# A change to a kernel

A Trainium2 kernel in raw Bass. Each change is traced through the code before it is run; then its result is given, and at the end why.

## The inputs

From the reference program:

~~~python
D_MODEL = 1024
BATCH = 1
SEQ = 1024
DEPTH = 2
DEC_BATCH = 8
DEC_SEQ = 4
PAST_LEN = 4096
PAGE_SIZE = 128
N_HEADS = 8
HEAD_DIM = 64
N_KV_HEADS = 2
GROUP = N_HEADS // N_KV_HEADS
ATTN_W = N_HEADS * HEAD_DIM
KV_W = N_KV_HEADS * HEAD_DIM
CONV_W = D_MODEL - ATTN_W
CONV_K = 3
WINDOW = 128
BLOCK = 128
W_BUF = min(WINDOW, PAST_LEN)
ROPE_THETA = 10000.0
PLE_DIM = 256
EPS = 1e-6
SCALE = HEAD_DIM ** -0.5
NEG = -1e30
IN_W = 2 * ATTN_W + 2 * KV_W + 4 * CONV_W
SPLITS = (ATTN_W, ATTN_W + KV_W, ATTN_W + 2 * KV_W, 2 * ATTN_W + 2 * KV_W,
          2 * ATTN_W + 2 * KV_W + CONV_W, 2 * ATTN_W + 2 * KV_W + 2 * CONV_W,
          2 * ATTN_W + 2 * KV_W + 3 * CONV_W)
kernel_name = "hymba_swa_sink_shortconv_ple_step"
_drawn_inputs = setup_inputs
def setup_inputs(seed: int = 0) -> dict:
    key = jax.random.key(seed)
    ks = jax.random.split(key, 18)
    f32 = jnp.float32
    n = lambda k, s, sc: jax.random.normal(k, s, f32) * sc
    return {
        "x_prompt": n(ks[0], (BATCH, SEQ, D_MODEL), 1.0),
        "x_sample": n(ks[1], (DEC_BATCH, DEC_SEQ, D_MODEL), 1.0),
        "cache_k": n(ks[2], (DEPTH, DEC_BATCH, W_BUF, N_KV_HEADS, HEAD_DIM), 1.0),
        "cache_v": n(ks[3], (DEPTH, DEC_BATCH, W_BUF, N_KV_HEADS, HEAD_DIM), 1.0),
        "state_conv": n(ks[4], (DEPTH, DEC_BATCH, CONV_K - 1, CONV_W), 1.0),
        "p_prompt": n(ks[5], (DEPTH, BATCH, SEQ, PLE_DIM), 1.0),
        "p_sample": n(ks[6], (DEPTH, DEC_BATCH, DEC_SEQ, PLE_DIM), 1.0),
        "g_norm": 1.0 + n(ks[7], (DEPTH, D_MODEL), 0.05),
        "w_in": n(ks[8], (DEPTH, D_MODEL, IN_W), D_MODEL ** -0.5),
        "sinks": n(ks[9], (DEPTH, N_HEADS), 0.5),
        "conv_w": n(ks[10], (DEPTH, CONV_K, CONV_W), CONV_K ** -0.5),
        "w_out": n(ks[11], (DEPTH, D_MODEL, D_MODEL), D_MODEL ** -0.5),
        "w_pg": n(ks[12], (DEPTH, D_MODEL, D_MODEL), D_MODEL ** -0.5),
        "w_pp": n(ks[13], (DEPTH, PLE_DIM, D_MODEL), PLE_DIM ** -0.5),
        "g_final": 1.0 + n(ks[14], (D_MODEL,), 0.05),
    }
def setup_inputs(seed=0):
    import zlib
    import numpy as np
    out = dict(_drawn_inputs(seed))
    spreads = {}
    factors = {'sinks': 8.0}
    for name, (base, spread) in spreads.items():
        noise = np.random.default_rng([zlib.crc32(name.encode()), seed]).standard_normal(out[name].shape)
        drawn = base * np.exp(spread * noise) if base else spread * noise
        out[name] = __import__('jax').numpy.asarray(drawn.astype(out[name].dtype))
    for name, factor in factors.items():
        out[name] = (out[name] * factor).astype(out[name].dtype)
    return out
~~~

## The kernel

This version passes the check below. Parts that the changes do not touch are left out, as marked.

~~~python
from contextlib import ExitStack
import concourse.bass as bass
from concourse import mybir
F32 = mybir.dt.float32
F32R = mybir.dt.float32r
U32 = mybir.dt.uint32
ALU = mybir.AluOpType
ACT = mybir.ActivationFunctionType
AX = mybir.AxisListType
P = 128
NEG = -1e30
EPS = 1e-6
def hybrid_trunk(nc, x_prompt, x_sample, cache_k, cache_v, state_conv, p_prompt, p_sample, g_norm, w_in,
                 sinks, conv_w, w_out, w_pg, w_pp, g_final, rope_cos, rope_sin, decode_mask,
                 y_prompt, y_sample, new_k_prompt, new_v_prompt, new_conv_prompt,
                 new_k_sample, new_v_sample, new_conv_sample):
    DEPTH, D = g_norm.shape
    SEQ = x_prompt.shape[1]
    DB, DS, _ = x_sample.shape
    NS = DB * DS
    T = SEQ + NS
    KT = D // P
    NCH = 3
    CH = T // NCH
    NB = SEQ // P
    PLE = p_prompt.shape[3]
    KP = PLE // P
    HD = cache_k.shape[4]
    H = sinks.shape[1]
    G = H // 2
    WB = cache_k.shape[2]
    CW = conv_w.shape[2]
    SCALE = float(HD) ** -0.5
    AW = H * HD
    LASTB = T - P
    assert T == NCH * CH and CH <= 512 and KT == 8 and HD == 64 and WB == P and G == 4 and CW == 4 * P
    C_Q, C_K, C_V = 0, AW, AW + P
    C_GA = AW + 2 * P
    C_BG, C_CG, C_HC, C_GC = (C_GA + AW + i * CW for i in range(4))
    A_TILES = [("k", 0, C_K)] + [("q", t, C_Q) for t in range(4)] + [("v", 0, C_V)]
# ... lines 41 to 43 left out
    NA = len(A_TILES)
    A_SLOTS, B_SLOTS = NCH * NA, NCH * KT
    GROUPS = A_SLOTS + B_SLOTS + 2 * B_SLOTS
    FT = NA + 2 * KT
    R_TURN, KC_TURN, SC_TURN, QPACK, V_TURN = (6, 3), 9, 10, 17, 19
    PV_AT = 4
    LAST_U = 2 * NB - 1
    def moved_by(slot):
        return [u for u in range(2 * NB) if start_of(u) + (6 if u == LAST_U else 7) == slot]
    R_TABLES, ROPES = 8, (9, 10, 11, 13, 16)
    X_FIRST, X_INSIDE = 5, {0: {2: 5, 5: 6}, 1: {2: 7, 4: 8}}
    X_SQUARES = {0: (NB, 3), 2: (4,), 3: (5,), 4: (6,), 5: (7,)}
    ROOT = (5, 2)
    D0, AT0 = 20, 26
    TAILS = 70
    NU = 2 * NB + 2
    P_LOADS, P_TURNS = (1, 4, 6), (2, 4, 6)
    def start_of(u):
        return AT0 + 12 * u // 5
    def at_slot(slot, **after):
        return [u for u in range(2 * NB) for d in after.values() if start_of(u) + d == slot]
    def decode_at(slot, d):
        return [g for g in range(2) if D0 + 3 * g + d == slot]
    def count(l, u):
        return l * NU + 2 + u
    def owned(l, c):
        return l * (2 * NB + 1) + 1 + 2 * min(NB, -(-(c + 1) * CH // P))
    def loads_of(w):
        f = w % FT
        if f < NA:
            return 2 if A_TILES[f][0] in ("q", "ga") else 1
        return 3 if f < NA + KT else 2
    def loaded_count(w):
        return 16 * sum(loads_of(i) for i in range(w % 2, w + 1, 2))
    def last_group(w):
        l, f = divmod(w, FT)
        if f < NA + KT:
            return l * GROUPS + NCH * f + NCH - 1
        return l * GROUPS + A_SLOTS + B_SLOTS + 2 * (NCH * (f - NA - KT) + NCH) - 1
    def uses(bank, g):
        return (g + 3 - bank) // 4
    def gates(l, kind, j, c):
        return l * B_SLOTS + (0 if kind == "gc" else 4 * NCH) + NCH * j + c + 1
    def exps(l, u):
        return l * (10 * NB + 4) + 4 + 5 * (u + 1)
    NSQ = B_SLOTS - NCH
    r_row = nc.dram_tensor("r_row", [DEPTH, T], F32, kind="Internal").ap()
    NTAIL = 5 + 2 * DS
    CONSTS = 16 * (1 + DEPTH * 4)
    with ExitStack() as ctx:
        at = [nc.sbuf_base + (-nc.sbuf_base) % 32]
        def place(name, shape, dtype, offset=None):
            n = 4
            for s in shape[1:]:
                n *= s
            if offset is None:
                offset = at[0]
                at[0] += n + (-n) % 32
            return nc.alloc_sbuf_tensor_at(name, shape, dtype, offset=offset), offset
        act, raw, rot, qps, vsa, kcT, vc, pw = [], [], [], [], [], [], [], []
# ... lines 104 to 161 left out
        ot = ptcp[:, 1, :]
        def v_of(m, b, g):
            half = vsa[m] if b < NB // 2 else vsb
            return half[:, b % (NB // 2), g, :, :].rearrange("p h d -> p (h d)")
        ytmp = yc[:, 0:T].rearrange("p (c n) -> p c n", c=NCH)
        pn = ptcp[:].rearrange("p a n -> p (a n)").rearrange("p (b n) -> p b n", b=4)
        def psum(name, shape):
            return ctx.enter_context(nc.psum_tensor(name, shape, F32))
        ring = psum("ring", [P, 4, 512])
        aux = psum("aux", [P, 4, 512])
        pS = aux[:, 0:2, :].rearrange("p a n -> p (a n)")
        pT1 = aux[:, 2, :]
        pO = aux[:, 3, :]
# ... lines 175 to 177 left out
        PARTS = ((0, 6), (6, NB + 1))
        Y_CUTS = (0, 3 * P, 6 * P, T)
        HALF = D // 2
        Y_OF = (((0, 0), (2, 0), (4, 1), (7, 0), (7, 1), (8, 1)),
                ((1, 0), (3, 0), (4, 0), (5, 0), (5, 1), (6, 0), (6, 1), (8, 0)))
        Y_OUT = ((0, 0), (1, 0), (2, 0), (3, 0), (4, 0), (4, 1), (5, 0), (5, 1),
                 (6, 0), (7, 0), (6, 1), (7, 1))
        Y_AT = (0, 3, 0, 3, 0, 1, 2, 0, 3)
        Y_INSIDE = {3: 2, 4: 3}
        LAST = [(6, 0), (6, 1), (7, 0), (7, 1), (6, 2), (7, 2)]
        def c_order(l):
            order = [(s // NCH, s % NCH) for s in range(B_SLOTS)]
            return order if l < DEPTH - 1 else order[:-len(LAST)] + LAST
        def added(l, f, c):
            return l * NSQ + [x for x in c_order(l) if x[0]].index((f, c)) + 1
        def c_cols(l, c):
            return slice(Y_CUTS[c], Y_CUTS[c + 1]) if l == DEPTH - 1 else slice(c * CH, (c + 1) * CH)
        def c_pair(l, pair, s, n):
            return pair[l == DEPTH - 1][:, s % 2, 0:n]
        def y_slots(part):
            return B_SLOTS - len(LAST) + LAST.index((KT - 1, part + 1)) + 1
        def y_part(b):
            return [p for p, (a, z) in enumerate(PARTS) if a <= b < z][0]
        def y_of(b):
            return ynat[:, b, :] if b < PARTS[0][1] else xnat[:, b, :]
        def y_half(b, h):
            return slice(0, D) if b < 4 else slice(h * HALF, (h + 1) * HALF)
        def y_stored(b, h=None):
            h = (b >= 4) if h is None else h
            e = [(b, h) in own for own in Y_OF].index(True)
            return y_ready[e], Y_OF[e].index((b, h)) + 1
# ... lines 209 to 219 left out
        S = {n: ctx.enter_context(nc.semaphore(n)) for n in names}
# ... lines 221 to 225 left out
        x_in = [ctx.enter_context(nc.semaphore(f"x_in{b}")) for b in range(NB + 1)]
        group_done, w_hi, w_lo, w_used, w_scaled = (S[n] for n in ("group_done", "w_hi", "w_lo", "w_used", "w_scaled"))
        def cols(c):
            return slice(c * CH, (c + 1) * CH)
        def xblock(b):
            return (b * P, P) if b < NB else (SEQ, NS)
        block = ctx.enter_context(nc.Block())
        @block.sync
        def _(sp):
            for l in range(DEPTH):
                for f in range(FT):
# ... lines 237 to 260 left out
                    if f < NA:
                        kind, j, c0 = A_TILES[f]
                        src = w_in[l].rearrange("(k p) n -> p k n", p=P)
                        if kind in ("q", "ga"):
                            for i in range(2):
                                c = c0 + (j + 4 * i) * HD
                                sp.dma_start(stage[:, s, 0:KT, i * HD:(i + 1) * HD],
                                             src[:, :, c:c + HD]).then_inc(loaded[s], 16)
                        else:
                            c = c0 + j * P
                            sp.dma_start(stage[:, s, 0:KT, :], src[:, :, c:c + P]).then_inc(loaded[s], 16)
                    elif f < NA + KT:
                        c = (f - NA) * P
                        for i in range(2):
                            sp.dma_start(stage[i * HD:(i + 1) * HD, s, 0:4, :],
                                         w_out[l, i * 4 * HD:(i + 1) * 4 * HD, c:c + P]
                                         .rearrange("(t p) n -> p t n", p=HD)).then_inc(loaded[s], 16)
                        sp.dma_start(stage[:, s, 4:8, :], w_out[l, AW:D, c:c + P]
                                     .rearrange("(t p) n -> p t n", p=P)).then_inc(loaded[s], 16)
# ... lines 280 to 310 left out
                    if f - NA in P_LOADS:
                        i = P_LOADS.index(f - NA)
                        if i == 0:
                            sp.wait_ge(S["tail_out"], 16 * NTAIL * (l + 1))
                            sp.wait_ge(S["o_taken"], (2 * NB + 1) * (l + 1))
                            sp.wait_ge(S["pv_done"], NU * (l + 1))
                        else:
                            sp.wait_ge(S["p_turned2"], 3 * l + i)
# ... lines 319 to 324 left out
            for b, h in Y_OUT:
                sp.wait_ge(*y_stored(b, h))
                part = y_half(b, h)
                sp.dma_start(y_prompt[0, b * P:(b + 1) * P, part], y_of(b)[:, part]).then_inc(S["y_out"], 16)
            sp.wait_ge(S["y_out"], 16 * (len(Y_OUT) + 1))
            sp.wait_ge(S["cache_out"], 16 * 2 * DEPTH)
            sp.wait_ge(S["tail_out"], 16 * NTAIL * DEPTH)
        @block.gpsimd
        def _(pool):
# ... lines 334 to 344 left out
            def mask(l, u):
                n = 3 * (l * (2 * NB - 2) + u - 2)
                halves = pw[1 - l % 2]
                cur, prev = dict(compare_op=ALU.is_ge, channel_multiplier=-1), dict(compare_op=ALU.is_gt, channel_multiplier=1)
                for part, ready in enumerate((S["ph_done"], S["pl_done"])):
                    own = slice(4 * part, 4 * part + 4)
                    pool.wait_ge(ready, l * 2 * NB + u + 1)
                    pool.affine_select(out=halves[:, 0, own], in_=halves[:, 1, own], fill=0.0, base=0,
                                       pattern=[[0, 4], [1, P]], **cur).then_inc(S["masked"], 1)
                pool.wait_ge(S["masked"], n + 2)
                pool.affine_select(out=halves[:, 1], in_=halves[:, 1], fill=0.0, base=0,
                                   pattern=[[0, 8], [-1, P]], **prev).then_inc(S["masked"], 1)
            def masks(l, f, slots):
                for slot in slots:
                    for u in at_slot(NCH * (f - 2) + slot, low=5):
                        if u >= 2:
                            mask(l, u)
            for l in range(DEPTH):
                for f in range(FT):
                    w = l * FT + f
                    s, n = w % 2, KT if f < NA + KT else KT + KP
                    pool.wait_ge(loaded[s], loaded_count(w))
                    if f < NA:
                        for k in range(0, n, 2):
                            part = stage[:, s, k:k + 2, :]
                            scaled = nc.gpsimd.tensor_tensor(part, part, gT[:, l, k:k + 2].rearrange("p (k a) -> p k a", a=1)
                                                             .to_broadcast([P, 2, P]), ALU.mult)
                        scaled.then_inc(w_scaled, 1)
                    masks(l, f, (1, 2, 3))
                    pool.wait_ge(w_hi, w + 1)
                    for k in range(0, n, 2):
                        rest = nc.gpsimd.tensor_tensor(ws[:, s, 1, k:k + 2, :], stage[:, s, k:k + 2, :],
                                                       ws[:, s, 0, k:k + 2, :].bitcast(F32), ALU.subtract)
                    rest.then_inc(w_lo, 1)
        @block.tensor
        def _(pe):
            def group(g, w, x, tiles, cs, waits=None, inside=None):
                out = ring[:, g % 4, 0:cs.stop - cs.start]
                if g >= 4:
                    pe.wait_ge(free[g % 4], g // 4)
                n = len(tiles)
                for i, (kw, kx) in enumerate(tiles):
                    if inside and i in inside:
                        inside[i]()
                    if waits:
                        pe.wait_ge(*waits(i))
                    for wp, xp in ((0, 0), (0, 1), (1, 0)):
                        mm = nc.tensor.matmul(out, ws[:, w % 2, wp, kw, :], x[:, xp, kx, cs],
                                              start=(i == 0 and wp == 0 and xp == 0), stop=(i == n - 1 and wp == 1))
                mm.then_inc(group_done, 1)
            def scores(l, u):
                b, g = u // 2, u % 2
                n = l * 2 * NB + u + 1
                pe.wait_ge(S["scores_taken"], count(l, u))
                pe.wait_ge(S["qk_hi"], 3 * n)
                pe.wait_ge(S["qk_lo"], 3 * n)
                keys = slice(0, P if b == 0 else 2 * P)
                for t in range(G):
                    for part in range(2):
                        mm = nc.tensor.matmul(pS4[:, t, keys], qst[:, g, t, :], kst[:, g, part, keys],
                                              start=(part == 0), stop=(part == 1))
                mm.then_inc(S["scores_done"], 1)
            def turn(l, u):
                pe.wait_ge(S["probs_ready"], count(l, u) + 1)
                pe.wait_ge(S["pl_done"], l * 2 * NB + u)
                for t in range(4):
                    mm = nc.tensor.transpose(pT1[:, t * P:(t + 1) * P], combs[u % 2][:, t, :], ident[:])
                mm.then_inc(S["p_turned"], 1)
            def pv(l, u):
                b, g = u // 2, u % 2
                m = 1 - l % 2
                n = 3 * (l * (2 * NB - 2) + u - 2)
                pe.wait_ge(S["o_taken"], l * (2 * NB + 1) + 1 + u)
                for which in range(1 if b == 0 else 2):
                    for part in range(2):
                        if b == 0:
                            pe.wait_ge(S["pl_done"], l * 2 * NB + u + 1)
                        else:
                            pe.wait_ge(S["masked"], n + (3 if which else part + 1))
                        mm = nc.tensor.matmul(pO, v_of(m, b - which, g),
                                              pw[m][:, which, 4 * part:4 * part + 4, :].rearrange("p a n -> p (a n)"),
                                              start=(which == 0 and part == 0), stop=(part == 1 and which == (b > 0)))
                mm.then_inc(S["pv_done"], 1)
            def decode_cache(l):
                mx = 1 - l % 2
                pe.wait_ge(S["q_packed"], l + 1)
                pe.wait_ge(S["kc_taken"], l + 1)
                pe.wait_ge(S["v_taken"], 2 * (l + 1))
                pe.wait_ge(S["v_lo"], 2 * (l + 1))
                n = 2 * G * DS
                for i in range(DB):
                    mm = nc.tensor.matmul(pS[:, i * n:(i + 1) * n], kcT[mx][:, i, :],
                                          qps[mx][:, :, i].rearrange("p g a b -> p g (a b)"), start=True, stop=True)
                mm.then_inc(S["dcache_done"], 1)
            def decode_scores(l, g):
                rows = slice(g * HD, (g + 1) * HD)
                pe.wait_ge(S["dcache_taken"], 2 * l + g + 1)
                nc.tensor.transpose(pS[:, 512:512 + P], skt, ident[:])
                mm = nc.tensor.matmul(pS[:, 512 + P:512 + P + NS],
                                      qps[1 - l % 2][rows, g].rearrange("p b a c -> p (b a c)"),
                                      kT[rows, SEQ:T], start=True, stop=True)
                mm.then_inc(S["scores_done"], 1)
            def decode_turn(l, g):
                pe.wait_ge(S["probs_ready"], l * NU + g + 1)
                pe.wait_ge(S["pt_taken"], 4 * l + 2 * g)
                pe.wait_ge(S["pl_done"], l * 2 * NB)
                flat = comb[:].rearrange("p a n -> p (a n)")
                nc.tensor.transpose(pT1[:, 0:P], flat[:, 0:P], ident[:])
                mm = nc.tensor.transpose(pT1[0:NS, P:2 * P], flat[:, P:P + NS], ident[:])
                mm.then_inc(S["p_turned"], 1)
            def decode_pv(l, g):
                rows = slice(g * HD, (g + 1) * HD)
                pe.wait_ge(S["pt_taken"], 4 * l + 2 * (g + 1))
                pe.wait_ge(S["o_taken"], l * (2 * NB + 1))
                pe.wait_ge(S["sc_taken"], l + 1)
                pe.wait_ge(S["vc_in"], 16 * (l + 1))
                nc.tensor.matmul(pO[rows, 0:P], vsmp[0:NS, rows], ptcp[0:NS, 1, 0:P], start=True, stop=False,
                                 skip_group_check=True)
                for i in range(DB):
                    r = slice(i * G * DS, (i + 1) * G * DS)
                    mm = nc.tensor.matmul(pO[rows, r], vc[1 - l % 2][:, i, rows], ptcp[:, 0, r], start=False,
                                          stop=(i == DB - 1), skip_group_check=True)
                mm.then_inc(S["pv_done"], 1)
            def column_sum(col, x, b):
                t0 = b * P if b < NB else LASTB
                return nc.tensor.matmul(pT1[:, col + b:col + b + 1], x[:, t0:t0 + P], ones[:, 0:1], start=True, stop=True)
            def square_sum(b, ready):
                pe.wait_ge(S["acc_done"], ready)
                return column_sum(0, acc, b)
            def turn_y(b):
# ... lines 475 to 482 left out
                for k in range(KT):
                    mm = nc.tensor.transpose(y_turns[Y_AT[b]][:, k * P:(k + 1) * P], xfin[:, k, t0:t0 + P], ident[:])
                    if k % 4 == 3:
                        mm.then_inc(S["y_turned"], 1)
            def turn_r(l):
                pe.wait_ge(S["r_ready"], l + 1)
                nc.tensor.transpose(pO[0:NB + 1, 0:P], nr[:, 5, :], ident[:]).then_inc(S["r_turned"], 1)
            def turn_x(b):
                n = xblock(b)[1]
                pe.wait_ge(x_in[b], 16)
                if b >= 3:
                    pe.wait_ge(S["x_lo"], b - 2)
                for k in range(KT):
                    mm = nc.tensor.transpose(x_turns[b % 3][:, k // 4, (k % 4) * P:(k % 4) * P + n],
                                             xnat[P - n:P, b, k * P:(k + 1) * P], ident[P - n:P, P - n:P])
                mm.then_inc(S["x_turned"], 1)
            def idle_turns(out, n):
                for _ in range(n):
                    nc.tensor.transpose(out, ident[:], ident[:])
            pe.wait_ge(const_made, 5)
            idle_turns(aux[:, 3, 0:P], 10)
            pe.wait_ge(S["g_in"], 16)
            rows = DEPTH * KT
            nc.tensor.transpose(ring[:, 1, 0:rows], vlast[0:rows, :], ident[0:rows, 0:rows]).then_inc(S["g_turned"], 1)
            idle_turns(aux[:, 3, 0:P], 8)
            for l in range(DEPTH):
# ... lines 509 to 511 left out
                for f in range(NA):
                    w = l * FT + f
                    for c in range(NCH):
                        s = NCH * f + c
                        inside = None
                        if l == 0 and f == 0:
                            for b in range(X_FIRST if c == 0 else 0):
                                turn_x(b)
                            pe.wait_ge(S["x_lo"], 3 * c + 3)
                            inside = {i: (lambda b=b: turn_x(b)) for i, b in X_INSIDE.get(c, {}).items()}
                        if l and f == 0 and c == 1:
                            inside = {b: (lambda b=b: square_sum(b, l * NSQ)) for b in range(KT)}
                        for u in at_slot(s, product=7):
# ... lines 525 to 527 left out
                        waits = None
                        if l and f == 0:
                            waits = lambda i, c=c: (S["out_split"], (l - 1) * B_SLOTS + NCH * i + c + 1)
                        group(g0 + s, w, xa, [(k, k) for k in range(KT)], cols(c), waits, inside)
                        if s == 1 and l:
                            square_sum(NB, l * NSQ).then_inc(S["ss_done"], 1)
                        if s == R_TURN[min(l, 1)]:
                            turn_r(l)
                        if s == KC_TURN:
                            pe.wait_ge(S["kc_in"], 16 * (l + 1))
                            for b in range(DB):
                                mm = nc.tensor.transpose(pS[:, b * P:(b + 1) * P], kside[:, b, :], ident[:])
                            mm.then_inc(S["kc_turned"], 1)
                        if s == SC_TURN:
                            pe.wait_ge(S["sc_in"], 16 * (l + 1))
                            pe.wait_ge(S["r_rows"], l + 1)
                            for j in range(4):
                                mm = nc.tensor.transpose(pO[:, j * 2 * DB:(j + 1) * 2 * DB], comb[0:2 * DB, j, :],
                                                         ident[0:2 * DB, 0:2 * DB])
                            mm.then_inc(S["sc_turned"], 1)
                        if s == V_TURN:
# ... lines 549 to 552 left out
                            for b in range(NB):
                                nc.tensor.transpose(pS[:, b * P:(b + 1) * P], vraw[:, b * P:(b + 1) * P], ident[:])
                            mm = nc.tensor.transpose(pO[0:NS, 0:P], vraw[:, SEQ:T], ident[:])
                            mm.then_inc(S["v_turned"], 1)
                        for g in decode_at(s, 4):
# ... lines 558 to 571 left out
                        if s == TAILS:
                            pe.wait_ge(S["tail_ready"], 4 * (l + 1))
                            pe.wait_ge(S["scores_taken"], (2 * NB + 2) * (l + 1))
                            for j in range(4):
                                nc.tensor.transpose(pS[0:2 + NS, j * P:(j + 1) * P], utail[:, j, :], ident[:])
                            nc.tensor.transpose(pS[:, 512:512 + P], kT[:, SEQ - P:SEQ], ident[:])
                            mm = nc.tensor.transpose(pS[0:NS, 640:640 + P], kT[:, SEQ:T], ident[:])
                            mm.then_inc(S["tail_turned"], 1)
                g0 += A_SLOTS
# ... lines 581 to 603 left out
                for s, (f, c) in enumerate(c_order(l)):
# ... lines 605 to 618 left out
                    if l == DEPTH - 1 and s == B_SLOTS - 2:
                        inside = {KT - 1: lambda: square_sum(0, added(DEPTH - 1, KT - 1, 1))}
                    if l == DEPTH - 1 and s == B_SLOTS - 1:
                        pe.wait_ge(S["mean_done"], DEPTH + 1)
                        turn_y(1)
                        inside = {i: (lambda b=b: turn_y(b)) for i, b in Y_INSIDE.items()}
                    group(g0 + 2 * s + (not end), w, xa, [(k, k) for k in range(KT)], cc, waits, inside)
                    if end:
                        group(g0 + 2 * s + 1, w, pT, [(KT + k, k) for k in range(KP)], cc)
                    if l == DEPTH - 1 and s == B_SLOTS - 2:
                        for b in range(1, PARTS[0][1]):
                            mm = square_sum(b, added(l, KT - 1, 1))
# ... lines 631 to 643 left out
        def _(sc):
            def split_weights(w):
                f = w % FT
                n = KT if f < NA + KT else KT + KP
                if f < NA:
                    sc.wait_ge(w_scaled, (w // FT) * NA + f + 1)
                else:
                    sc.wait_ge(loaded[w % 2], loaded_count(w))
                if w >= 2:
                    sc.wait_ge(group_done, last_group(w - 2) + 1)
                    sc.wait_ge(w_lo, w - 1)
                nc.scalar.activation(ws[:, w % 2, 0, 0:n, :], stage[:, w % 2, 0:n, :], ACT.Copy).then_inc(w_hi, 1)
            def bank(g, n=CH):
                sc.wait_ge(group_done, g + 1)
                return ring[:, g % 4, 0:n]
            def high(dst, s, ready):
                sc.wait_ge(*ready)
                nc.scalar.activation(dst, tmp[:, s % 2, :], ACT.Copy).then_inc(S["hi_out"], 1)
            sc.dma_start(vlast[0:DEPTH * KT, :], g_norm.rearrange("l (k p) -> (l k) p", p=P)).then_inc(S["g_in"], 16)
            sc.wait_ge(const_made, 5)
            nc.scalar.activation(nr[:, 1, 0:1], ones[:, 0:1], ACT.Sqrt)
            sc.wait_ge(S["g_turned"], 1)
            nc.scalar.activation(gT[:, 0:DEPTH, :].rearrange("p l k -> p (l k)"), ring[:, 1, 0:DEPTH * KT], ACT.Copy)\
              .then_inc(S["g_ready"], 1)
            squared = [0]
            def square_x(b):
                r0 = P - xblock(b)[1]
                squared[0] += 1
                if squared[0] > 1:
                    sc.wait_ge(S["x_sq"], squared[0] - 1)
                nc.scalar.activation(diag[r0:P, 0:KT, :].rearrange("p a n -> p (a n)"), xnat[r0:P, b, :], ACT.Square,
                                     accum_out=nr[r0:P, 6, b:b + 1]).then_inc(S["x_sq"], 1)
            for b in range(NB + 1):
                t0, n = xblock(b)
                sc.wait_ge(S["x_turned"], b + 1)
                src = x_turns[b % 3].rearrange("p a (k n) -> p (a k) n", n=P)[:, :, 0:n]
                nc.scalar.activation(act[0][:, 0, :, t0:t0 + n], src, ACT.Copy).then_inc(S["x_hi"], 1)
                for i in {4: (0,), 5: (1,), 6: (2,)}.get(b, ()):
                    square_x(i)
                if b == 7:
                    split_weights(1)
            def y_root(part):
                bs = slice(*PARTS[part])
                sc.wait_ge(S["mean_done"], DEPTH + 1 + part)
                nc.scalar.activation(nr[:, 1, bs], nr[:, 0, bs], ACT.Sqrt).then_inc(S["root_done"], 1)
            def y_evict(b, h=0):
                part = y_half(b, h)
                sc.wait_ge(S["y_turned"], 2 * b + (part.stop // HALF))
                sc.wait_ge(S["r_done"], 1 + y_part(b))
                nc.scalar.activation(y_of(b)[:, part], y_turns[Y_AT[b]][:, part], ACT.Copy, scale=nr[:, 5, b:b + 1])\
                  .then_inc(y_ready[1], 1)
            sums = 0
            for l in range(DEPTH):
# ... lines 697 to 699 left out
                for s in range(A_SLOTS):
# ... lines 701 to 704 left out
                    freed = (free[g % 4], uses(g % 4, g + 1))
                    if c == 0 and w >= 1:
                        split_weights(w + 1)
                    for u in at_slot(s, exps=1):
                        sc.wait_ge(S["negm_done"], 2 * (count(l, u) + 1))
                        cb = combs[u % 2]
                        for t in range(4):
# ... lines 712 to 714 left out
                    for u in at_slot(s, split=-3):
                        b, gg = u // 2, u % 2
                        own, other = slice(gg * HD, (gg + 1) * HD), slice((1 - gg) * HD, (2 - gg) * HD)
                        if u < 2:
                            sc.wait_ge(S["roped"], 5 * (l + 1))
                        else:
                            sc.wait_ge(S["scores_done"], count(l, u - 2) + 1)
                        tok = slice(b * P, (b + 1) * P)
                        key = slice(b % 2 * P, (b % 2 + 1) * P)
                        nc.scalar.activation(qst[own, gg, :, :], raw[m][own, :, tok], ACT.Copy).then_inc(S["qk_hi"], 1)
                        nc.scalar.activation(kst[own, gg, 0, key], kT[own, tok], ACT.Copy).then_inc(S["qk_hi"], 1)
                        nc.scalar.activation(kst[other, gg, 0, key], kT[own, tok], ACT.Copy).then_inc(S["qk_hi"], 1)
                    if s and A_TILES[(s - 1) // NCH][0] == "ga":
                        sums += 1
                        high(mx[:, 0, A_TILES[(s - 1) // NCH][1], cols((s - 1) % NCH)], s, (S["sum_ready"], sums))
                    if l == 0:
                        for b in X_SQUARES.get(s, ()):
                            square_x(b)
                    if s == ROOT[min(l, 1)]:
                        sc.wait_ge(S["mean_done"], l + 1)
                        nc.scalar.activation(nr[:, 1, :], nr[:, 0, :], ACT.Sqrt).then_inc(S["root_done"], 1)
                    if kind in ("k", "q"):
                        dst = kT[:, cols(c)] if kind == "k" else raw[m][:, j, cols(c)]
                        nc.scalar.activation(dst, bank(g), ACT.Copy).then_inc(free[g % 4], 1)
                    if s == R_TURN[min(l, 1)]:
                        rows = vlast[0:NB + 1, :]
                        sc.wait_ge(S["r_turned"], l + 1)
                        if l:
                            sc.wait_ge(S["tail_out"], 16 * NTAIL * l)
                        nc.scalar.activation(rows, pO[0:NB + 1, 0:P], ACT.Copy).then_inc(S["r_rows"], 1)
                        sc.wait_ge(S["r_rows"], l + 1)
                        sc.dma_start(r_row[l, 0:SEQ].rearrange("(b p) -> b p", p=P), rows[0:NB, :]).then_inc(S["r_out"], 16)
                        sc.dma_start(r_row[l:l + 1, SEQ:T], rows[NB:NB + 1, P - NS:P]).then_inc(S["r_out"], 16)
                        sc.wait_ge(S["r_out"], 32 * (l + 1))
                        sc.dma_start(rb[:], r_row[l:l + 1, :].to_broadcast([P, T])).then_inc(S["rb_done"], 16)
                    if s == V_TURN:
                        sc.wait_ge(S["v_turned"], l + 1)
                        src = pS.rearrange("p (b g d) -> p b g d", g=2, d=HD)
                        nc.scalar.activation(vsa[m][:, :, :, 0, :], src[:, 0:NB // 2], ACT.Copy).then_inc(S["v_hi"], 1)
                        nc.scalar.activation(vsb[:, :, :, 0, :], src[:, NB // 2:NB], ACT.Copy).then_inc(S["v_hi"], 1)
                        nc.scalar.activation(vlast[:], pS[:, (NB - 1) * P:NB * P], ACT.Copy).then_inc(S["v_taken"], 1)
                        nc.scalar.activation(vsmp[0:NS, :], pO[0:NS, 0:P], ACT.Copy).then_inc(S["v_taken"], 1)
                    if s == KC_TURN:
                        sc.wait_ge(S["kc_turned"], l + 1)
                        nc.scalar.activation(kcT[m][:], pS.rearrange("p (b n) -> p b n", n=P), ACT.Copy)\
                          .then_inc(S["kc_taken"], 1)
                    if s == SC_TURN:
                        sc.wait_ge(S["sc_turned"], l + 1)
                        nc.scalar.activation(scT[:], pO[:, 0:8 * DB].rearrange("p (j n) -> p j n", j=4), ACT.Copy)\
                          .then_inc(S["sc_taken"], 1)
                    if 1 <= f < 6 and c == 0:
                        i = f - 1
                        for h in range(g - NCH, g):
                            sc.wait_ge(free[h % 4], uses(h % 4, h + 1))
                        src = kT[:] if i == 0 else raw[m][:, i - 1, :]
                        for a in range(4):
                            o = a ^ 1
                            dst = rot[m][32 * a:32 * a + 32, :] if i == 0 else rotq[m][32 * a:32 * a + 32, i - 1, :]
                            sc.dma_start(dst, src[32 * o:32 * o + 32, :]).then_inc(rot_in[i], 16)
                    for u in at_slot(s, norm=2):
                        sc.wait_ge(S["inverse_ready"], l * 2 * NB + u + 1)
                        for t in range(4):
                            scaled = nc.scalar.activation(combs[u % 2][:, t, :], combs[u % 2][:, t, :], ACT.Copy,
                                                          scale=st[:, 6, t:t + 1])
                        scaled.then_inc(S["probs_ready"], 1)
                    if kind in ("gc", "ga"):
                        sc.wait_ge(*freed)
                        nc.scalar.activation(gate[:, s % 2, :], gate[:, s % 2, :], ACT.Silu).then_inc(S["gate_out"], 1)
                    for gg in decode_at(s, 4):
                        if gg == 1:
                            sc.wait_ge(S["pv_done"], l * NU + 2)
                            nc.scalar.activation(raw[m][:, :, SEQ:T].rearrange("p h (b s) -> p b h s", s=DS),
                                                 pO[:, 0:P].rearrange("p (b h s) -> p b h s", h=G, s=DS), ACT.Copy)\
                              .then_inc(S["o_taken"], 1)
                    for u in moved_by(s):
                        gg = u % 2
                        own, other = slice(gg * HD, (gg + 1) * HD), slice((1 - gg) * HD, (2 - gg) * HD)
                        sc.wait_ge(S["pv_done"], count(l, u) + 1)
                        nc.scalar.activation(ot[own, :], pO[other, :], ACT.Copy).then_inc(S["o_shifted"], 1)
                    for u in at_slot(s, turn=4):
                        sc.wait_ge(S["p_turned"], count(l, u) + 1)
                        sc.wait_ge(S["pv_done"], count(l, u))
                        dst = pw[m][:, 0 if u < 2 else 1, 0:4, :].rearrange("p a n -> p (a n)")
                        nc.scalar.activation(dst, pT1, ACT.Copy).then_inc(S["ph_done"], 1)
                    for u in at_slot(s, cur=0):
                        b = u // 2
                        sc.wait_ge(S["scores_done"], count(l, u) + 1)
                        nc.scalar.activation(combs[u % 2], pS4[:, :, b % 2 * P:(b % 2 + 1) * P], ACT.Copy).then_inc(S["cur_taken"], 1)
                    for gg in decode_at(s, 1):
                        sc.wait_ge(S["negm_done"], 2 * (l * NU + gg + 1))
                        flat = comb[:].rearrange("p a n -> p (a n)")[:, 0:P + NS]
                        nc.scalar.activation(flat, flat, ACT.Exp, bias=st[:, 1, 0:1], scale=SCALE,
                                             accum_out=st[:, 4, 0:1]).then_inc(S["exp_done"], 1)
                        nc.scalar.activation(st[:, 3, 0:1], st[:, 2, 0:1], ACT.Exp).then_inc(S["exp_done"], 1)
                    for gg in decode_at(s, 0):
                        sc.wait_ge(S["dcache_done"], l + 1)
                        src = pS[:, 0:2 * P].rearrange("p (b g n) -> p g b n", g=2, n=G * DS)[:, gg]
                        nc.scalar.activation(skt.rearrange("p (b n) -> p b n", n=G * DS), src, ACT.Copy)\
                          .then_inc(S["dcache_taken"], 1)
                    if kind == "bg":
                        high(mx[:, 0, 4 + j, cols(c)], s, freed)
                    if s == TAILS:
                        sc.wait_ge(S["tail_turned"], l + 1)
                        ctail = comb[:].rearrange("p a n -> p (a n)")[0:2 + NS, :]
                        nc.scalar.activation(ctail, pS[0:2 + NS, 0:512], ACT.Copy).then_inc(S["tail_taken"], 1)
                        nc.scalar.activation(ptcp[:, 0, 0:P], pS[:, 512:512 + P], ACT.Copy).then_inc(S["tail_taken"], 1)
                        nc.scalar.activation(ptcp[0:NS, 0, P:2 * P], pS[0:NS, 640:640 + P], ACT.Copy)\
                          .then_inc(S["tail_taken"], 1)
                sums += 1
                high(mx[:, 0, 3, cols(NCH - 1)], A_SLOTS, (S["sum_ready"], sums))
                g0 += A_SLOTS
                for s in range(B_SLOTS):
                    f, c = s // NCH, s % NCH
                    if c == 0:
                        split_weights(l * FT + NA + f + 1)
                    sums += 1
                    high(xa[:, 0, f, cols(c)], s, (S["sum_ready"], sums))
                    if c == 0 and f in P_TURNS:
                        i = P_TURNS.index(f)
                        sc.wait_ge(S["p_turned2"], 3 * l + i + 1)
                        t0, n = (i * 512, 512) if i < 2 else (SEQ, NS)
                        if i == 0:
                            sc.wait_ge(S["tail_out"], 16 * NTAIL * (l + 1))
                        nc.scalar.activation(pT[:, 0, :, t0:t0 + n], pS.rearrange("p (k n) -> p k n", k=KP)[:, :, 0:n],
                                             ACT.Copy).then_inc(S["p_hi"], 1)
                g0 += B_SLOTS
                for s, (f, c) in enumerate(c_order(l)):
                    w = l * FT + NA + KT + f
                    if c == 0 and w + 1 < DEPTH * FT:
                        split_weights(w + 1)
                    end = s > 0
                    g = g0 + 2 * s + (not end)
                    cc = c_cols(l, c)
                    n = cc.stop - cc.start
                    if l == DEPTH - 1 and s == B_SLOTS - 1:
                        y_evict(1)
                        nc.scalar.activation(nr[:, 6, 1:2], ones[:, 0:1], ACT.Sigmoid)
# ... lines 852 to 856 left out
                    nc.scalar.activation(c_pair(l, gates_of, s, n), src, ACT.Sigmoid).then_inc(free[g % 4], 1)
                    if l == DEPTH - 1 and s == B_SLOTS - 2:
                        y_root(0)
                    if l == DEPTH - 1 and s == B_SLOTS - 1:
                        nc.scalar.activation(nr[:, 6, 0:1], ones[:, 0:1], ACT.Sqrt)
                    if l < DEPTH - 1:
# ... lines 863 to 865 left out
                    else:
# ... lines 867 to 869 left out
                        last = xfin[:, f, cc]
                    if l == DEPTH - 1 and s == B_SLOTS - 1:
                        sc.wait_ge(S["sq_out"], (l + 1) * B_SLOTS)
                    else:
# ... lines 874 to 876 left out
                    if l == DEPTH - 1:
                        if s == 0:
                            sc.wait_ge(S["gf_in"], 16)
                        nc.scalar.activation(last, last, ACT.Copy, scale=gT[:, DEPTH, f:f + 1]).then_inc(S["y_scaled"], 1)
            y_evict(5, 0)
            y_root(1)
# ... lines 883 to 889 left out
        def _(ve):
            V = nc.vector
            steps = [0]
            def link(ins):
                steps[0] += 1
                ins.then_inc(S["dve_step"], 1)
                ve.wait_ge(S["dve_step"], steps[0])
            def mean(n, sums, bs=slice(0, NB + 1)):
                V.tensor_scalar(nr[:, 0, bs], sums, 1.0 / D, EPS, ALU.mult, ALU.add).then_inc(S["mean_done"], 1)
            def norm_scale(n, bs=slice(0, NB + 1)):
                ve.wait_ge(S["root_done"], n + 1)
                link(V.reciprocal(nr[:, 2, bs], nr[:, 1, bs]))
                link(V.tensor_tensor(nr[:, 3, bs], nr[:, 2, bs], nr[:, 2, bs], ALU.mult))
                link(V.scalar_tensor_tensor(nr[:, 4, bs], nr[:, 3, bs], -0.5, nr[:, 0, bs], ALU.mult, ALU.mult))
                last = V.scalar_tensor_tensor(nr[:, 5, bs], nr[:, 4, bs], 1.5, nr[:, 2, bs], ALU.add, ALU.mult)
                if n < DEPTH:
                    last.then_inc(S["r_ready"], 1)
                else:
                    last.then_inc(S["r_done"], 1)
                    ve.wait_ge(S["r_done"], n - DEPTH + 1)
            def bank(g, n=CH):
                ve.wait_ge(group_done, g + 1)
                return ring[:, g % 4, 0:n]
            highs = [0]
            def low(x, t, c, s, done):
                dst, hi = x[:, 1, t, cols(c)], x[:, 0, t, cols(c)]
                highs[0] += 1
                ve.wait_ge(S["hi_out"], highs[0])
                V.tensor_tensor(dst, tmp[:, s % 2, :], hi.bitcast(F32), ALU.subtract).then_inc(done, 1)
# ... lines 919 to 927 left out
            def add_squares(l, s):
                f, c = c_order(l)[s]
                cc = c_cols(l, c)
                ve.wait_ge(S["sq_out"], l * B_SLOTS + s + 1)
                if f == 0:
                    return
                if f >= 2:
                    ve.wait_ge(S["acc_done"], added(l, f - 1, c))
                V.tensor_tensor(acc[:, cc], acc[:, cc], yc[:, cc], ALU.add).then_inc(S["acc_done"], 1)
            def scale_y(b, h=0):
                part = y_half(b, h)
                ve.wait_ge(S["y_turned"], 2 * b + (part.stop // HALF))
                V.tensor_scalar(y_of(b)[:, part], y_turns[Y_AT[b]][:, part], nr[:, 5, b:b + 1], None, ALU.mult)\
                 .then_inc(y_ready[0], 1)
            def y_norm(part):
                bs = slice(*PARTS[part])
                ve.wait_ge(S["ss_done"], DEPTH + part)
                mean(DEPTH + part, pT1[:, bs], bs)
                norm_scale(DEPTH + part, bs)
            for l in range(DEPTH):
# ... lines 948 to 983 left out
                def divide(l, u):
                    ve.wait_ge(S["exp_done"], exps(l, u))
                    link(V.tensor_tensor(st[:, 5, :], st[:, 4, :], st[:, 3, :], ALU.add))
                    ve.wait_ge(S["probs_ready"], count(l, u))
                    V.reciprocal(st[:, 6, :], st[:, 5, :]).then_inc(S["inverse_ready"], 1)
                def decode_divide(l, g):
                    flat = comb[:].rearrange("p a n -> p (a n)")[:, 0:P + NS]
                    ve.wait_ge(S["exp_done"], exps(l, -1) - 2 + 2 * g)
                    link(V.tensor_tensor(st[:, 5, 0:1], st[:, 4, 0:1], st[:, 3, 0:1], ALU.add))
                    link(V.reciprocal(st[:, 6, 0:1], st[:, 5, 0:1]))
                    V.tensor_scalar(flat, flat, st[:, 6, 0:1], None, ALU.mult).then_inc(S["probs_ready"], 1)
                def scores_of(l, u):
                    b, gg = u // 2, u % 2
                    U = count(l, u)
# ... lines 998 to 1009 left out
                def decode_scores_of(l, gg):
                    U = l * NU + gg
                    flat = comb[:].rearrange("p a n -> p (a n)")[:, 0:P + NS]
                    ve.wait_ge(S["scores_done"], U + 1)
                    V.tensor_tensor(flat, pS[:, 512:512 + P + NS], dmask[:, 0:P + NS], ALU.add).then_inc(S["scores_taken"], 1)
                    ve.wait_ge(S["scores_taken"], U + 1)
                    link(V.tensor_reduce(st[:, 0, 0:1], flat, AX.X, ALU.max))
                    V.scalar_tensor_tensor(st[:, 1, 0:1], st[:, 0, 0:1], -SCALE, nsink[:, l, H + gg:H + gg + 1],
                                           ALU.mult, ALU.min).then_inc(S["negm_done"], 1)
                    ve.wait_ge(S["negm_done"], 2 * U + 1)
                    V.tensor_tensor(st[:, 2, 0:1], st[:, 1, 0:1], sinkd[:, l, gg:gg + 1], ALU.add)\
                     .then_inc(S["negm_done"], 1)
                def split_low(l, u):
                    b, gg = u // 2, u % 2
                    own, other = slice(gg * HD, (gg + 1) * HD), slice((1 - gg) * HD, (2 - gg) * HD)
                    tok = slice(b * P, (b + 1) * P)
                    key = slice(b % 2 * P, (b % 2 + 1) * P)
                    ve.wait_ge(S["qk_hi"], 3 * (l * 2 * NB + u) + 2)
                    V.tensor_tensor(qst[other, gg, :, :], raw[m][own, :, tok], qst[own, gg, :, :].bitcast(F32),
                                    ALU.subtract).then_inc(S["qk_lo"], 1)
                    for half in (own, other):
                        V.tensor_tensor(kst[half, gg, 1, key], kT[own, tok],
                                        kst[own, gg, 0, key].bitcast(F32), ALU.subtract).then_inc(S["qk_lo"], 1)
                def probs_low(l, u):
                    which = 0 if u < 2 else 1
                    flat = "p a n -> p (a n)"
                    ve.wait_ge(S["ph_done"], l * 2 * NB + u + 1)
                    V.tensor_tensor(pw[m][:, which, 4:8, :].rearrange(flat), pT1,
                                    pw[m][:, which, 0:4, :].bitcast(F32).rearrange(flat), ALU.subtract)\
                     .then_inc(S["pl_done"], 1)
                def take_o(l, u):
                    b, gg = u // 2, u % 2
                    own = slice(gg * HD, (gg + 1) * HD)
                    ve.wait_ge(S["o_shifted"], l * 2 * NB + u + 1)
                    V.tensor_tensor(raw[m][own, :, b * P:(b + 1) * P], pO[own, :].rearrange("p (t n) -> p t n", t=4),
                                    ot[own, :].rearrange("p (t n) -> p t n", t=4), ALU.add).then_inc(S["o_taken"], 1)
                for s in range(A_SLOTS):
                    f, c = s // NCH, s % NCH
# ... lines 1048 to 1215 left out
_INS = ["x_prompt", "x_sample", "cache_k", "cache_v", "state_conv", "p_prompt", "p_sample", "g_norm", "w_in",
        "sinks", "conv_w", "w_out", "w_pg", "w_pp", "g_final"]
def _constants(seq, batch, steps, past, head_dim, group, window):
    import numpy as np
    inv = (10000.0 ** (-np.arange(0, head_dim, 2) / head_dim)).astype(np.float32)
    pos = np.concatenate([np.arange(seq), np.tile(past + np.arange(steps), batch)]).astype(np.float32)
# ... lines 1222 to 1229 left out
    return (np.tile(cos, (4, 1)), np.concatenate([-sin, sin] * 2, 0),
            np.concatenate([mask, flags], 1).astype(np.float32))
def kernel(**inputs):
# ... lines 1233 to 1238 left out
    def give(name, a):
        arrays[f"in_{name}_dram"] = a
        args.append(nc.dram_tensor(f"in_{name}_dram", a.shape, _mybir.dt.from_np(a.dtype), kind="ExternalInput").ap())
# ... lines 1242 to 1253 left out
    for i, s in enumerate(outs):
        args.append(nc.dram_tensor(f"out_{i}_dram", s, f32, kind="ExternalOutput").ap())
# ... lines 1256 to 1259 left out
~~~

## The check

Each version is built for the chip and then run in the instruction-level simulator with its race detector on. The run must end, and the outputs must be finite and agree with the reference within bounds. A version can fail by a data race, a semaphore race, a deadlock, NaN or inf, wrong values, a read of memory that it has not written, or a refusal by the build. The simulator fills memory that was never written with NaN and refuses most reads of bytes that still belong to an earlier tile.

## Change 1, to the kernel above

~~~diff
--- before.py
+++ after.py
@@ -415,15 +415,29 @@
                 m = 1 - l % 2
                 n = 3 * (l * (2 * NB - 2) + u - 2)
                 pe.wait_ge(S["o_taken"], l * (2 * NB + 1) + 1 + u)
-                for which in range(1 if b == 0 else 2):
+                own = [slice(4 * part, 4 * part + 4) for part in range(2)]
+                if b == 0:
                     for part in range(2):
-                        if b == 0:
-                            pe.wait_ge(S["pl_done"], l * 2 * NB + u + 1)
-                        else:
-                            pe.wait_ge(S["masked"], n + (3 if which else part + 1))
-                        mm = nc.tensor.matmul(pO, v_of(m, b - which, g),
-                                              pw[m][:, which, 4 * part:4 * part + 4, :].rearrange("p a n -> p (a n)"),
-                                              start=(which == 0 and part == 0), stop=(part == 1 and which == (b > 0)))
+                        pe.wait_ge(S["pl_done"], l * 2 * NB + u + 1)
+                        mm = nc.tensor.matmul(pO, v_of(m, b, g), pw[m][:, 0, own[part], :].rearrange("p a n -> p (a n)"),
+                                              start=(part == 0), stop=(part == 1))
+                    mm.then_inc(S["pv_done"], 1)
+                    return
+                o4 = pO.rearrange("p (t n) -> p t n", t=4)
+                early, late = slice(0, P // 2), slice(P // 2, P)
+                for part in range(2):
+                    pe.wait_ge(S["masked"], n + part + 1)
+                    nc.tensor.matmul(o4[:, :, late], v_of(m, b, g), pw[m][:, 0, own[part], late],
+                                     start=(part == 0), stop=False, skip_group_check=True)
+                pe.wait_ge(S["masked"], n + 3)
+                for part in range(2):
+                    nc.tensor.matmul(o4[:, :, early], v_of(m, b - 1, g), pw[m][:, 1, own[part], early],
+                                     start=(part == 0), stop=False, skip_group_check=True)
+                for part in range(2):
+                    nc.tensor.matmul(o4[:, :, early], v_of(m, b, g)[early], pw[m][early, 0, own[part], early],
+                                     start=False, stop=(part == 1), skip_group_check=True)
+                    mm = nc.tensor.matmul(o4[:, :, late], v_of(m, b - 1, g)[late], pw[m][late, 1, own[part], late],
+                                          start=False, stop=(part == 1), skip_group_check=True)
                 mm.then_inc(S["pv_done"], 1)
             def decode_cache(l):
                 mx = 1 - l % 2
@@ -771,6 +785,11 @@
                             o = a ^ 1
                             dst = rot[m][32 * a:32 * a + 32, :] if i == 0 else rotq[m][32 * a:32 * a + 32, i - 1, :]
                             sc.dma_start(dst, src[32 * o:32 * o + 32, :]).then_inc(rot_in[i], 16)
+                    for u in moved_by(s):
+                        gg = u % 2
+                        own, other = slice(gg * HD, (gg + 1) * HD), slice((1 - gg) * HD, (2 - gg) * HD)
+                        sc.wait_ge(S["pv_done"], count(l, u) + 1)
+                        nc.scalar.activation(ot[own, :], pO[other, :], ACT.Copy).then_inc(S["o_shifted"], 1)
                     for u in at_slot(s, norm=2):
                         sc.wait_ge(S["inverse_ready"], l * 2 * NB + u + 1)
                         for t in range(4):
@@ -786,11 +805,6 @@
                             nc.scalar.activation(raw[m][:, :, SEQ:T].rearrange("p h (b s) -> p b h s", s=DS),
                                                  pO[:, 0:P].rearrange("p (b h s) -> p b h s", h=G, s=DS), ACT.Copy)\
                               .then_inc(S["o_taken"], 1)
-                    for u in moved_by(s):
-                        gg = u % 2
-                        own, other = slice(gg * HD, (gg + 1) * HD), slice((1 - gg) * HD, (2 - gg) * HD)
-                        sc.wait_ge(S["pv_done"], count(l, u) + 1)
-                        nc.scalar.activation(ot[own, :], pO[other, :], ACT.Copy).then_inc(S["o_shifted"], 1)
                     for u in at_slot(s, turn=4):
                         sc.wait_ge(S["p_turned"], count(l, u) + 1)
                         sc.wait_ge(S["pv_done"], count(l, u))
~~~

### Trace

1. The diff, in order.
 - Hunk 1, `pv` on the tensor queue. The `b == 0` path is written out separately and returns early. For `b > 0`, `o4` views `pO` as [128, 4, 128], with columns cut into `early` 0:64 and `late` 64:128. Eight matmuls replace four, four of them with 64-row operands. The semaphores are `masked`, `pl_done`, `o_taken` and `pv_done`.
 - Hunk 2, scalar queue: the `moved_by(s)` block (reads `pO`, writes `ot`, waits `pv_done`, increments `o_shifted`) is put before the `norm=2` block.
 - Hunk 3: the same block is removed from its place after the `decode_at(s, 4)` block.

2. The `b == 0` path (u = 0, 1). It waits `pl_done >= l*16 + u + 1` and issues two matmuls over `pw[m][:, 0, own[part], :]`, with start on part 0 and stop on part 1. The old loop with `which = 0` gave the same operands, flags and wait, and `stop=(part == 1 and which == (b > 0))` was true at part 1. One `pv_done` increment follows, so the count per unit is unchanged.

3. Do the shapes hold for b > 0? `pO = aux[:, 3, :]` is [128, 512]. `o4[:, :, late]` is [128, 4, 64], that is 256 outputs per partition inside one 2 KiB bank. The moving operand `pw[m][:, 0, own[part], late]` is [128, 4, 64], with equal counts. `v_of(m, b, g)` is [128, 128], so the output has 128 partitions. In the last four matmuls, `[early]` takes partitions 0:64 of both operands and `[late]` takes 64:128 of both, so the start partitions 0 and 64 match within each matmul. No buffer is new, and `pw` and `v_of` are written by the same producers as before.

4. Does the cut lose attention terms? `mask` keeps, in the current half, keys not above the query: `cur` uses `is_ge` with channel multiplier -1 and pattern +1. In the previous half it keeps keys above the query. For early queries 0..63, current keys 64..127 are zero, so `[early]` covers current and all previous keys are used. For late queries 64..127, all current keys are used and only previous keys 65..127 can be non-zero, so `[late]` covers them. The algebra is sound if everything is summed.

5. Are the waits enough? Per unit the pool raises `masked` three times: part 0, part 1, previous half. For l = 0, u = 2, n = 0: the late matmuls wait 1 and 2, then 3 before the previous half is read. The later `[early]` reads of the current half stand behind 3 as well. For u = 15 in layer 0, n = 39 and the waits are 40, 41, 42. In layer 1, u = 2 gives n = 42. No read goes ahead of its mask, and `o_taken >= l*17 + 1 + u` still guards the overwrite of `pO`.

6. Do the start flags let each half accumulate? The tensor queue's order for u = 2 is:
 - L0: `o4[:, :, late]`, current keys, part 0, start=True.
 - L1: late, current, part 1, start=False.
 - E0: `o4[:, :, early]`, previous keys, part 0, start=True.
 - E1: early, previous, part 1, start=False.
 - E2 and E3: early, current `[early]`, start=False.
 - L2 and L3: late, previous `[late]`, start=False, interleaved with E2 and E3.
 Early and late columns share bank 3 of `aux` and all four quadrants, since every output has 128 partitions. The Trainium skill's PSUM page states that a first-of-group matmul clears the written bits of the whole 2 KiB bank on each quadrant its output touches, whichever columns it writes. It leaves the data alone, and a later matmul without the flag overwrites where the bit is clear.

7. Following those bits. L0 clears all and sets the late columns. L1 adds, so the late columns hold the full current-block sum. E0, with `start=(part == 0)` true, clears the bank again: the late bits go to 0 and the early bits to 1. E1 and E2 add on early. L2 (`start=False`) finds the late bits clear, so it overwrites the current-block sum with the previous-key product of part 0 and sets the bits. E3 adds on early, and L3 adds on late the previous-key product of part 1. The late columns end with previous keys only; both current contributions are lost. `skip_group_check=True` marks the groups as unchecked and does not alter the bits.

8. How large is it? For query 127 no previous key passes `key > query`, so its output becomes 0 instead of the weighted sum over its current keys. Queries 64..126 lose every current key. This holds for u = 2..15 in both layers, that is half the queries of blocks 1 to 7. The values stay finite: L2 writes real products and nothing unwritten is read. They flow through `moved_by`, `take_o`, `raw`, the output projection and `y_prompt`, and also alter layer 1's keys and values.

9. Is there also a bank conflict inside the tensor queue? E2 uses rows 0:64 and L2 rows 64:128, and both write bank 3 of `aux` next to each other with no wait. The same skill page says that matmuls of different row tiles writing one bank at once collide on silicon, and software must keep them apart. E2/L2, L2/E3 and E3/L3 are exposed to this. Whether the race detector models two row tiles of one engine is not shown. So this is a real second hazard, less certain to be reported than the lost sums.

10. The moved scalar block: can it deadlock? `start_of` gives 26, 28, 30, 33, ..., 59, 62. Moves fall at slots 33, 35, 37, ..., 66 for u = 0..14, and at 68 for u = 15. At slot 35, `moved_by` gives u = 1 and `norm=2` gives u = 3 (33 + 2). The move now waits for `pv(1)` before normalising u = 3. `pv(1)` needs `pl_done`, whose `ph_done` the scalar queue raised at slot 32, and `o_taken` for u = 0, from the move of slot 33. For u >= 2 it needs masks that depend on slot start + 4, also earlier. Neither needs the norm of this slot directly. The tensor lines that place `turn` and `pv` in a slot are left out, so their relative order there is not visible; no cycle follows from the printed ones.

11. Memory order of that move. `ot` is overwritten for u only after `pv_done` reaches count + 1, and `pv(u)` had waited for `o_taken` covering `take_o(u - 1)`, the last reader of `ot`. The `decode_at(s, 4)` block runs at slots 24 and 27, before the first move at 33, so swapping those two changes no actual order.

12. Weighing. The cleared written bits of step 7 lose the current-block sum for late queries on every schedule, deterministically and with finite values, which points to a mismatch against the reference. The row-tile collision of step 9 is possible and would be met earlier in the run, but detection of it is unsure. A hang from the moved block has no printed support. The forecast is wrong values, with a reported PSUM conflict as the main alternative.

Verdict before the run: it gives wrong values (chance of passing: 6 in 100).

### Result

The version failed with a data race.

~~~text
PsumBankConflict: PSUM bank conflict (core 0): PE WRITE(aux) and the earlier PE WRITE(aux) both use PSUM bank 7, partitions 0-31, and nothing orders them: the earlier instruction is PE instruction #1108 and engine PE is only synchronized with PE instructions through #1059. PSUM collision: two Tensor Engine matmuls from different row tiles (stationary operands at SBUF partitions 0 and 64, tiling mode 64x128) write the same PSUM bank quadrant (partitions 0-127 and 0-127) without ordering. The PE array runs different row tiles of one tiling mode concurrently; on trn2 this is NRT error 1004 (PSUM_COLLISION) at 4 or more fp32 columns per matmul and silently wrong sums at 1-2 columns.
Prior Instruction I-2699 :  PE Matmult out=[dt.float32@aux_set+1536:[[2048, 128], [128, 4], [1, 64]]] in=[dt.float32r@pw1_69_set:[[2048, 64], [128, 4], [1, 64]], dt.float32r@vsa1_66_set+256:[[1024, 64], [1, 128]]] start_tensor_calc=False stop_tensor_calc=False tile_size=(64, 128) tile_position=(0, 0) 
Current Instruction I-2700 :  PE Matmult out=[dt.float32@aux_set+1600:[[2048, 128], [128, 4], [1, 64]]] in=[dt.float32r@pw1_69_set+132160:[[2048, 64], [128, 4], [1, 64]], dt.float32r@vsa1_66_set+65536:[[1024, 64], [1, 128]]] start_tensor_calc=False stop_tensor_calc=False tile_size=(64, 128) tile_position=(64, 0) 
~~~

## Trying a fix

Step 9 names this fault: I-2699 is E2, tile position (0, 0), and I-2700 is L2, position (64, 0), both writing bank 7 unordered. The repair needs a completion wait between row tiles. Step 7's second start flag is a separate fault, mended here too.

~~~diff
--- before.py
+++ after.py
@@ -219,4 +219,5 @@
             gf_in y_scaled y_turned y_ready0 y_ready1 y_out cache_out dve_step pool_step""".split()
         S = {n: ctx.enter_context(nc.semaphore(n)) for n in names}
+        early_done = ctx.enter_context(nc.semaphore("pv_early_done"))
         const_made, consts_in = S["const_made"], S["consts_in"]
         loaded = [S["loaded0"], S["loaded1"]]
@@ -433,8 +434,11 @@
                 for part in range(2):
                     nc.tensor.matmul(o4[:, :, early], v_of(m, b - 1, g), pw[m][:, 1, own[part], early],
-                                     start=(part == 0), stop=False, skip_group_check=True)
+                                     start=False, stop=False, skip_group_check=True)
                 for part in range(2):
-                    nc.tensor.matmul(o4[:, :, early], v_of(m, b, g)[early], pw[m][early, 0, own[part], early],
-                                     start=False, stop=(part == 1), skip_group_check=True)
+                    mm = nc.tensor.matmul(o4[:, :, early], v_of(m, b, g)[early], pw[m][early, 0, own[part], early],
+                                          start=False, stop=(part == 1), skip_group_check=True)
+                mm.then_inc(early_done, 1)
+                pe.wait_ge(early_done, n // 3 + 1)
+                for part in range(2):
                     mm = nc.tensor.matmul(o4[:, :, late], v_of(m, b - 1, g)[late], pw[m][late, 1, own[part], late],
                                           start=False, stop=(part == 1), skip_group_check=True)
~~~

E3's completion increment orders both lower-row matmuls before L2 and L3. The target n // 3 + 1 is 1 through 14 in layer 0 and 15 through 28 in layer 1. L0 alone clears the bank, so E0 overwrites early columns and the late sum survives. The next unit waits on o_taken. Remaining risks are the new semaphore's allocation, unseen group-state handling and the moved scalar block; the patch should pass. Chance of passing: 82 in 100.

The patched version passed the check.

The run confirms that the patched version passes the simulated check; it was not run on a chip. The wait on `early_done` cures the collision by ordering the row tiles, and all eight matmuls of the change stay. It gives up any overlap of the lower-row and upper-row pairs. The try says that the repair needs such a wait, but a wait is only one repair: contracting over all 128 partitions again, as before the change, would also leave no pair of row tiles. The changed start flag of E0 and the new order were tested only together, so the run alone proves neither hunk necessary.

## Why change 1 failed

The deciding rule is on the Trainium skill's PSUM page: different row tiles must not write one bank at the same time, and software has to order them. Disjoint columns do not help. Before the change, every matmul of `pv` contracted over all 128 partitions, so `pv` held no pair of row tiles.

The fault is real on a chip: the page measured error 1004 for such row-tile writes at four or more fp32 columns, and each of these matmuls writes 256.

The trace in hindsight. Step 9 found the exact pair, "E2 uses rows 0:64 and L2 rows 64:128", and the rule. It then doubted the detector, and step 12 ranked the collision below the lost sums. The printed text showed that the check runs with a race detector and fails a version by a data race. The collision is met inside `pv` itself, whereas wrong values appear when outputs are compared at the end. Step 12's own remark that it "would be met earlier in the run" should have decided the rank.

Steps 6 to 8 stand by the skill's rule on the second `start=(part == 0)`. Their outcome was never run by itself: the failing version stopped first, and the patched version has both faults mended. The patched version also keeps the scalar block where the change moved it and ends, which agrees with step 10's finding of no cycle.

To carry over. When a change slices the contraction rows of matmuls that share a PSUM bank, compare the start partitions of the stationary operands: different row tiles of one tiling mode writing one bank and quadrant with no wait between them can collide, even at disjoint columns. Rank such a race above wrong sums, which show only at the end.
